# A change to a kernel

A Trainium2 kernel in Tile. Each change is traced through the code before it is run; then its result is given, and at the end why.

## The inputs

From the reference program:

~~~python
D_MODEL = 1024
BATCH = 1
SEQ = 256
DEPTH = 2
N_A_LAYERS = DEPTH // 2
N_B_LAYERS = DEPTH - N_A_LAYERS
HEAD_DIM = 64
SB_HEADS = D_MODEL // HEAD_DIM
SWA_Q_HEADS = D_MODEL // HEAD_DIM
SWA_KV_HEADS = 4
SWA_GROUP = SWA_Q_HEADS // SWA_KV_HEADS
WINDOW = 128
Q_BLOCK = 128
D_FF = 2816
ROPE_THETA = 10000.0
RMS_EPS = 1e-6
FFN_RES_SCALE = 0.5
kernel_name = "yoco_stickbreak_swa_sink_macaron"
_drawn_inputs = setup_inputs
def setup_inputs(seed: int = 0) -> dict:
    key = jax.random.key(seed)
    ks = jax.random.split(key, 20)
    f32 = jnp.float32
    def w(k, shape, fan_in):
        return jax.random.normal(k, shape, f32) * (fan_in ** -0.5)
    def gain(k, shape):
        return 1.0 + 0.02 * jax.random.normal(k, shape, f32)
    return {
        "x": jax.random.normal(ks[0], (BATCH, SEQ, D_MODEL), f32),
        "ffn1_norm": gain(ks[1], (DEPTH, D_MODEL)),
        "ffn1_w_in": w(ks[2], (DEPTH, D_MODEL, 2 * D_FF), D_MODEL),
        "ffn1_w_out": w(ks[3], (DEPTH, D_FF, D_MODEL), D_FF),
        "mix_norm": gain(ks[4], (DEPTH, D_MODEL)),
        "ffn2_norm": gain(ks[5], (DEPTH, D_MODEL)),
        "ffn2_w_in": w(ks[6], (DEPTH, D_MODEL, 2 * D_FF), D_MODEL),
        "ffn2_w_out": w(ks[7], (DEPTH, D_FF, D_MODEL), D_FF),
        "sb_w_qkv": w(ks[8], (N_A_LAYERS, D_MODEL, 3 * SB_HEADS * HEAD_DIM), D_MODEL),
        "sb_w_o": w(ks[9], (N_A_LAYERS, SB_HEADS * HEAD_DIM, D_MODEL), SB_HEADS * HEAD_DIM),
        "kv_norm": gain(ks[10], (D_MODEL,)),
        "kv_w": w(ks[11], (D_MODEL, 2 * SWA_KV_HEADS * HEAD_DIM), D_MODEL),
        "swa_w_q": w(ks[12], (N_B_LAYERS, D_MODEL, SWA_Q_HEADS * HEAD_DIM), D_MODEL),
        "swa_sinks": 0.5 * jax.random.normal(ks[13], (N_B_LAYERS, SWA_Q_HEADS), f32),
        "swa_w_o": w(ks[14], (N_B_LAYERS, SWA_Q_HEADS * HEAD_DIM, D_MODEL), SWA_Q_HEADS * HEAD_DIM),
        "final_norm": gain(ks[15], (D_MODEL,)),
    }
def setup_inputs(seed=0):
    import zlib
    import numpy as np
    out = dict(_drawn_inputs(seed))
    spreads = {}
    factors = {'ffn1_norm': 4.679,
     'mix_norm': 4.036,
     'ffn2_norm': 5.643,
     'kv_norm': 8.0,
     'swa_sinks': 31.089,
     'final_norm': 8.177}
    for name, (base, spread) in spreads.items():
        noise = np.random.default_rng([zlib.crc32(name.encode()), seed]).standard_normal(out[name].shape)
        drawn = base * np.exp(spread * noise) if base else spread * noise
        out[name] = __import__('jax').numpy.asarray(drawn.astype(out[name].dtype))
    for name, factor in factors.items():
        out[name] = (out[name] * factor).astype(out[name].dtype)
    return out
~~~

## The kernel

This version passes the check below. Parts that the changes do not touch are left out, as marked.

~~~python
from contextlib import ExitStack
import concourse.bass as bass
import concourse.tile as tile
from concourse import bass_utils, mybir
from concourse.masks import make_identity
from concourse._compat import with_exitstack
F32 = mybir.dt.float32
F32R = mybir.dt.float32r
BF16 = mybir.dt.bfloat16
AF = mybir.ActivationFunctionType
ALU = mybir.AluOpType
AX = mybir.AxisListType
P = 128
D = 1024
KD = D // P
NT = 2
S = NT * P
DFF = 2816
KF = DFF // P
HD = 64
H = 16
# ... lines 22 to 42 stand in the diff
    tc: tile.TileContext,
    x, ffn1_norm, ffn1_w_in, ffn1_w_out, mix_norm, ffn2_norm, ffn2_w_in, ffn2_w_out,
    sb_w_qkv, sb_w_o, kv_norm, kv_w, swa_w_q, swa_sinks, swa_w_o, final_norm,
    rope, out,
):
    nc = tc.nc
    PE, ACT, DVE, POOL = nc.tensor, nc.scalar, nc.vector, nc.gpsimd
# ... lines 50 to 52 left out
    const = sb("const", 1)
    hpool = sb("hpool", 1)
    npool = sb("npool", 2)
    xtp = sb("xtp", 1)
    rawp = sb("rawp", RAWS)
    pairp = sb("pairp", PAIRS)
    kvp = sb("kvp", 1)
    psum = sb("psum", 3, space=bass.MemoryType.PSUM)
    def bank(name):
        return psum.tile([P, 512], F32, name=name, tag="bank", bufs=6)
    def tp(name):
        return psum.tile([P, 512], F32, name=name, tag="tp", bufs=2)
    class Weave:
        def __init__(self):
            self.time, self.chains, self.inside, self.critical = 0.0, [], False, 0
# ... lines 68 to 74 left out
        def step(self, c):
# ... lines 76 to 81 left out
        def start(self, gen):
            c = [self.time, gen]
            self.chains.append(c)
            self.step(c)
            return c
        def wait_for(self, cond):
            while not cond():
                c = min(self.chains, key=lambda c: c[0])
                self.time = max(self.time, c[0])
                self.step(c)
                if not self.inside:
                    stream.pump()
        def wait(self, *cs):
            self.wait_for(lambda: not any(c in self.chains for c in cs))
        def until(self, *cs):
            while any(c in self.chains for c in cs):
                yield 200
    class Stream:
        def __init__(self):
            self.plan, self.tiles = [], []
            self.loads, self.taken, self.free = 0, 0, [0.0] * PAIRS
            self.work, self.next, self.hold = None, 0.0, False
        def add(self, src, a, b, uses):
            self.plan.append((src, a, b, uses))
        def load(self, most=1000):
            while self.loads < most and self.loads < len(self.plan) and self.loads < len(self.tiles) + RAWS - (self.work is not None):
                src, a, b, uses = self.plan[self.loads]
# ... lines 109 to 117 stand in the diff
            raw, a, b, uses = self.plan[n]
            hi = pairp.tile([P, a, b], F32R, name="w_hi", tag="hi")
            lo = pairp.tile([P, a, b], F32R, name="w_lo", tag="lo")
            self.tiles.append([hi, lo, uses])
            if raw is None:
# ... lines 123 to 128 stand in the diff
                    eng.tensor_sub(out=l_[:, prev], in0=r[:, prev], in1=h_[:, prev].bitcast(F32))
                if i < a * b:
                    prev = slice(i, i + PIECE)
                    ACT.copy(out=h_[:, prev], in_=r[:, prev])
                    yield
        def piece(self, now=True):
            if self.work is None:
                if not self.free or len(self.tiles) == len(self.plan) or (not now and self.free[0] > weave.time):
                    return False
                self.free.pop(0)
                self.load()
                self.work = self.split(len(self.tiles))
            try:
                next(self.work)
            except StopIteration:
                self.work = None
                self.load()
            return True
# ... lines 147 to 150 left out
        def take(self):
            n = self.taken
            self.taken += 1
            while len(self.tiles) <= n or (len(self.tiles) == n + 1 and self.work is not None):
                assert self.piece(), "no room for the next weight tile"
            return self.tiles[n]
        def used(self, tile_):
            tile_[2] -= 1
# ... lines 159 to 177 stand in the diff
    POOL.tensor_copy(out=identb, in_=ident)
    mhalf = const.tile([P, 1], F32, name="mhalf")
    POOL.memset(mhalf, -0.5)
    def triangle(name, base, sign, value, dt):
        f = const.tile([P, P], F32, name=name + "_f", tag="tri_f", bufs=2)
        POOL.memset(f, 0.0)
        POOL.affine_select(out=f, in_=f, compare_op=ALU.is_ge, fill=value, base=base,
                           pattern=[[-sign, P]], channel_multiplier=sign)
        m = const.tile([P, P], dt, name=name)
        POOL.tensor_copy(out=m, in_=f)
# ... lines 188 to 191 left out
    for i, (base, sign) in enumerate(((-1, -1), (0, 1))):
        POOL.affine_select(out=mask_win[:, i * P:(i + 1) * P], in_=mask_win[:, i * P:(i + 1) * P],
                           compare_op=ALU.is_ge, fill=NEG, base=base, pattern=[[-sign, P]],
                           channel_multiplier=sign)
    ntri = triangle("ntri", -1, -1, -1.0, F32R)
    onesf = const.tile([P, P], F32, name="onesf", tag="tri_f", bufs=2)
    POOL.memset(onesf, -1.0)
    nones = const.tile([P, P], F32R, name="nones")
# ... lines 200 to 225 stand in the diff
    def transposes(ps, srcs):
        for i, src in enumerate(srcs):
            PE.transpose(out=ps[:, i * P:(i + 1) * P], in_=src, identity=ident)
# ... lines 229 to 242 stand in the diff
            mm(ps, *pair, first and i == 0, last and i == 2)
        stream.used(w)
        cols(ps.shape[-1], 3)
    def new_xT(pool, name):
        return (pool.tile([P, KD, S], F32R, name=name + "_h", bufs=1),
                pool.tile([P, KD, S], F32R, name=name + "_l", bufs=1))
# ... lines 249 to 285 stand in the diff
        plan512(wv, 2 * D)
        for g in range(4):
            if g == 3:
                plan512(wv, 2 * D + 512)
            plan256(wv, 256 * g)
            plan256(wv, D + 256 * g)
        plan_out(sb_w_o[0])
        plan_ffn(ffn2_w_in[0], ffn2_w_out[0])
        stream.add(None, KD, S, 2 * KD)
        plan_ffn(ffn1_w_in[1], ffn1_w_out[1], lambda: plan512(by_k(kv_w), 0))
# ... lines 296 to 335 stand in the diff
                for j in range(2):
                    for k in ks[-2:]:
                        mms(t, k, (j,))
                    done[t].append(j)
# ... lines 340 to 387 stand in the diff
            vs = v(i)
            mm(ops[rs, i * S:(i + 1) * S], vs[0], w[:, i * S:(i + 1) * S], i == 0, False)
            mm(ops[rs, i * S + P:(i + 1) * S], vs[1], w[:, 512 + i * P:512 + (i + 1) * P], False, i == 1)
            cols(384, 4)
    def two(ap):
# ... lines 393 to 409 stand in the diff
            n = 2 * g + par
# ... lines 411 to 418 stand in the diff
                mm(z1[:, i * P:(i + 1) * P], kT[rs, i, P:S], qT[rs, i, P:S], i == 0, False)
            mm(two(z0)[:, :, 0:P], identb, twice(mask_sb), False, False)
            mm(two(z1[:, 0:S]), identb, twice(mask_sb), False, True)
            cols(768, 4)
# ... lines 423 to 434 left out
            sh = pool.tile([P, 768], F32R, name="sp_h")
            sl = pool.tile([P, 768], F32R, name="sp_l")
# ... lines 437 to 439 left out
            for s_ in (sh, sl):
                mm(z0, ntri, s_[:, 0:512], False, False)
                mm(two(z0)[:, :, P:S], nones, two(s_[:, 512:768]), False, s_ is sl)
                mm(z1[:, 0:S], ntri, s_[:, 512:768], False, s_ is sl)
# ... lines 444 to 454 stand in the diff
            av(ops[g], par, e, lambda i: [v[t][:, (4 * g + 2 * i + par) * HD:(4 * g + 2 * i + par + 1) * HD]
# ... lines 456 to 461 stand in the diff
        for g in range(4):
            if g == 3:
                values(1)
            pair = (stream.take(), stream.take())
            qT = pool.tile([P, 2, S], F32, name="qT")
# ... lines 467 to 475 stand in the diff
        return chains
    def delayed(ns, gen):
        yield ns
        yield from gen
    def rotary(dst, tmp, src, t, table, nh):
        cos = rp[:, t, table].unsqueeze(1).to_broadcast([P, nh, HD])
        sin = rp[:, t, table + 1].unsqueeze(1).to_broadcast([P, nh, HD])
        DVE.tensor_mul(out=tmp[:, :, 0:32], in0=src[:, :, 32:64], in1=sin[:, :, 0:32])
        DVE.tensor_mul(out=tmp[:, :, 32:64], in0=src[:, :, 0:32], in1=sin[:, :, 32:64])
        DVE.tensor_mul(out=dst, in0=src, in1=cos)
# ... lines 486 to 529 stand in the diff
            ACT.copy(out=qT[:, 4 * j:4 * j + 4, t * P:(t + 1) * P], in_=quarters(tps))
            yield Y_QT[1]
        ops = [None] * 4
        pts = {}
        def heads(g, par, qs):
            n = 2 * g + par
            yield from weave.until(*qs)
# ... lines 537 to 542 stand in the diff
            for i in range(2):
                mm(z1[:, i * P:(i + 1) * P], qT[rs, 2 * g + i, 0:P], kT_s[rs, g, 0:P], i == 0, False)
            cols(768, 4)
            heads_ = [4 * g + 2 * i + par for i in range(2)]
# ... lines 547 to 549 left out
            views += [(2 + i, z1[:, i * P:(i + 1) * P], e[:, 512 + i * P:512 + (i + 1) * P], mask_win[:, P:S])
                      for i in range(2)]
            for i, src, dst, mask in views:
# ... lines 553 to 558 stand in the diff
            sk = sinks[:, heads_[0]:heads_[1] + 1:2].unsqueeze(1).to_broadcast([P, 2, 2])
            DVE.tensor_tensor(out=two(es), in0=sk, in1=two(m), op=ALU.subtract)
            yield Y_B[0]
# ... lines 562 to 565 left out
            yield Y_B[1]
            DVE.tensor_add(out=sm, in0=sm, in1=es)
            DVE.reciprocal(out=sm, in_=sm)
# ... lines 569 to 574 stand in the diff
                k0, k1 = slice(i * S, i * S + P), slice(i * S + P, (i + 1) * S)
                PE.transpose(out=pt[0][:, k0], in_=e[:, q0], identity=ident)
                PE.transpose(out=pt[0][:, k1], in_=e[:, k0], identity=ident)
                PE.transpose(out=pt[1][:, i * P:(i + 1) * P], in_=e[:, k1], identity=ident)
                cols(768)
# ... lines 580 to 603 stand in the diff
                chains[-1] = weave.start(delayed(Y_UB[j] * (n % 4), heads(n // 2, n % 2, (qs[j, 0], qs[j, 1]))))
        return chains
    def phase(fn, bufs=2):
        with tc.tile_pool(name="phase", bufs=bufs, reuse_waits="tile") as pool:
            return fn(pool)
    def one(pool, name):
# ... lines 610 to 671 stand in the diff
def _rope():
    import numpy as np
    half = HD // 2
# ... lines 675 to 679 left out
def kernel(**inputs):
# ... lines 681 to 688 left out
    for name, a in given:
        a = _np.ascontiguousarray(a)
        arrays[f"in_{name}_dram"] = a
        args.append(nc.dram_tensor(f"in_{name}_dram", a.shape, _mybir.dt.from_np(a.dtype), kind="ExternalInput").ap())
    for i, (shape, dtype) in enumerate(_OUTS):
        dt = _mybir.dt.from_np(_np.dtype(dtype))
        args.append(nc.dram_tensor(f"out_{i}_dram", shape, dt, kind="ExternalOutput").ap())
# ... lines 696 to 699 left out
~~~

## The check

Each version is built for the chip and then run in the instruction-level simulator with its race detector on. The run must end, and the outputs must be finite and agree with the reference within bounds. A version can fail by a data race, a semaphore race, a deadlock, NaN or inf, wrong values, a read of memory that it has not written, or a refusal by the build. The simulator fills memory that was never written with NaN and refuses most reads of bytes that still belong to an earlier tile. Tile gives a tile its slot at its first write; tiles of one tag take their slots in the order in which the code first writes them, while other ready work may be reordered; a deadlock over slots is found when the kernel is built.

## Change 1, to the kernel above

~~~diff
--- before.py
+++ after.py
@@ -22,21 +22,34 @@
 KVH = 4
 EPS = 1e-6
 NEG = -1.0e30
-FIRST_X = [(0, 0), (0, 1), (1, 0), (1, 1), (0, 2), (1, 2), (0, 3), (1, 3)]
-Y_X1 = 2500
-Y_A = 3600, 3900, 2600
-Y_FREE, Y_KV = 800, 1500
-Y_UA, Y_UB, Y_QK, G_TP = 5000, (4500, 4500), 1000, 2
-Y_QT, Y_KT, Y_O = (3500, 1200), 3500, 2500
-Y_HT = 3500
-Y_INTO = 5000, 5000
-Y_B = 1700, 2600, 2200, 1800
-Y_SQ, Y_POW, Y_XN, Y_XT = 1400, 800, (900, 400), 1600
-FIRST = [(0, 0), (0, 1), (0, 2), (1, 0), (1, 1), (0, 3), (1, 2), (1, 3)]
-PAIRS, RAWS, PIECE, EVERY, SOLO = 5, 3, 512, 1000, 4
-TAIL = 6
-ORDER_FFN = [(t, [k]) for k in range(KF - TAIL) for t in range(NT)] + [(t, list(range(KF - TAIL, KF))) for t in range(NT)]
-ORDER_O = [(0, [0, 1, 2, 3, 4, 5]), (1, [0, 1]), (0, [6, 7]), (1, [2, 3, 4, 5, 6, 7])]
+Y_A = (3600, 3900, 3100)
+Y_FREE = 900
+Y_KV = 700
+Y_UA = 4100
+Y_UB = (4500, 4500)
+Y_QK = 1000
+G_TP = 3
+Y_QT = (4000, 1200)
+Y_KT = 3500
+Y_O = 3700
+Y_INTO = 2000
+Y_B = (1700, 2300, 2200, 1500)
+Y_ST = (600, 600, 1200)
+Y_SG = (700, 600)
+Y_SQ0 = 300
+Y_SQ = 1700
+Y_POW = 500
+Y_NAT = (3000, 2500)
+PAIRS = 5
+RAWS = 3
+PIECE = 512
+EVERY = 1000
+SOLO = 0
+TAIL = 4
+ORDER_O = [((0, 1, 2, 3), (0, 1, 2, 3, 4, 5)), ((4, 5, 6, 7), (0, 1, 2, 3, 4, 5))]
+TAIL_N = 8
+N_KV = 1
+ORDER_FFN = [(t, [k]) for k in range(KF - TAIL_N) for t in range(NT)] + [(t, list(range(KF - TAIL_N, KF))) for t in range(NT)]
 @with_exitstack
 def kernel_body(
     ctx: ExitStack,
@@ -109,9 +122,11 @@
                 raw = None
                 if src is not None:
                     raw = rawp.tile([P, a, b], F32, name="raw", tag="raw")
-                    step = a if self.loads else 1
-                    for i in range(0, a, step):
-                        nc.sync.dma_start(out=raw[:, i:i + step], in_=src[:, i:i + step])
+                    if self.loads == 1:
+                        for i in range(0, a, 2):
+                            nc.sync.dma_start(out=raw[:, i:i + 2], in_=src[:, i:i + 2])
+                    elif self.loads:
+                        nc.sync.dma_start(out=raw, in_=src)
                 self.plan[self.loads] = (raw, a, b, uses)
                 self.loads += 1
         def split(self, n):
@@ -123,6 +138,13 @@
                 return
             r, h_, l_ = [w.rearrange("p a b -> p (a b)") for w in (raw, hi, lo)]
             prev = None
+            if n == 0:
+                for i in range(0, a * b, PIECE):
+                    now = slice(i, i + PIECE)
+                    ACT.copy(out=h_[:, now], in_=r[:, now])
+                    POOL.tensor_sub(out=l_[:, now], in0=r[:, now], in1=h_[:, now].bitcast(F32))
+                    yield
+                return
             for i in range(0, a * b + PIECE, PIECE):
                 if prev:
                     eng = POOL if i == PIECE and n >= SOLO and not weave.critical else DVE
@@ -159,19 +181,33 @@
             if tile_[2] == 0:
                 self.free.append(weave.time + Y_FREE)
     weave, stream = Weave(), Stream()
-    held = []
+    busy = [0]
+    def room(n):
+        return busy[0] + n <= 6
+    def grab(n):
+        while not room(n):
+            yield 200
+        busy[0] += n
     def mm(ps, lhsT, rhs, start, stop):
         PE.matmul(ps, lhsT=lhsT, rhs=rhs, start=start, stop=stop, skip_group_check=True)
     def cols(n, passes=1):
         weave.spend(passes * max(n, 256) / 2.4)
-    def gain(vec):
-        g = npool.tile([P, D], F32, name="gain", tag="gain")
-        nc.sync.dma_start(out=g, in_=vec.unsqueeze(0).to_broadcast([P, D]))
-        return g
-    h = [hpool.tile([P, D], F32, name=f"h{t}") for t in range(NT)]
-    nc.sync.dma_start(out=h[0], in_=x[0, 0:P, :])
-    g_first = npool.tile([P, D], F32, name="gain", tag="gain")
-    nc.sync.dma_start(out=g_first, in_=ffn1_norm[0].unsqueeze(0).to_broadcast([P, D]))
+    hT = hpool.tile([P, KD, S], F32, name="hT")
+    hN = hpool.tile([P, NT, D], F32, name="hN")
+    grow = const.tile([64, P], F32, name="grow")
+    gcol = const.tile([P, 64], F32, name="gcol")
+    norms = [(ffn1_norm, 16), (mix_norm, 16), (ffn2_norm, 16), (kv_norm, 8)]
+    def gain_rows(i):
+        vec, n = norms[i]
+        src = vec.rearrange("l (m p) -> (l m) p", p=P) if n == 16 else vec.rearrange("(m p) -> m p", p=P)
+        nc.sync.dma_start(out=grow[16 * i:16 * i + n, :], in_=src)
+    def gain(i, layer=0):
+        return gcol[:, 16 * i + 8 * layer:16 * i + 8 * layer + 8]
+    xs = x[0].rearrange("(t p) d -> p t d", p=P)
+    def load_x(c):
+        nc.sync.dma_start(out=hN[:, :, 256 * c:256 * c + 256], in_=xs[:, :, 256 * c:256 * c + 256])
+    gain_rows(0)
+    load_x(0)
     ident = const.tile([P, P], F32, name="ident")
     make_identity(nc, ident)
     identb = const.tile([P, P], BF16, name="identb")
@@ -200,26 +236,51 @@
     POOL.tensor_copy(out=nones, in_=onesf)
     def half(j):
         return slice(j * 512, (j + 1) * 512)
-    def square(t, j, ssq):
-        junk = npool.tile([P, 512], BF16, name="junk", tag="junk", bufs=1)
-        ACT.activation(out=junk, in_=h[t][:, half(j)], func=AF.Square, scale=1.0 / 32.0,
-                       accum_out=ssq[:, j:j + 1])
-    def weight(t, j, hg, g):
-        DVE.tensor_mul(out=hg[:, half(j)], in0=h[t][:, half(j)], in1=g[:, half(j)])
-    def new_stats():
-        return (npool.tile([P, 2], F32, name="ssq", tag="ssq", bufs=4),
-                npool.tile([P, D], F32, name="xn", tag="xn"))
-    def root(ssq):
-        base = npool.tile([P, 1], F32, name="base", tag="base", bufs=4)
-        DVE.scalar_tensor_tensor(out=base, in0=ssq[:, 0:1], scalar=EPS, in1=ssq[:, 1:2],
-                                 op0=ALU.add, op1=ALU.add)
-        rstd = npool.tile([P, 1], F32, name="rstd", tag="rstd", bufs=4)
-        POOL.tensor_tensor(out=rstd, in0=base, in1=mhalf, op=ALU.pow)
-        return rstd
-    def scaled(hg, rstd):
-        for j in range(2):
-            DVE.tensor_scalar(out=hg[:, half(j)], in0=hg[:, half(j)], scalar1=rstd, scalar2=None, op0=ALU.mult)
-        return hg
+    class Norm:
+        def __init__(self, xT_, g):
+            self.xh, self.xl = xT_
+            self.g, self.seen, self.made = g, 0, [None] * KD
+            self.acc = npool.tile([P, S], F32, name="sq_acc", tag="sq_acc")
+            self.rb = npool.tile([P, S], F32, name="rb", tag="rb")
+            self.rs, self.root = None, None
+        def part(self, k):
+            scaled_parts(self.xh, self.xl, self.g, k)
+            self.square(k)
+        def square(self, k):
+            sq = self.acc
+            if self.seen:
+                sq = npool.tile([P, S], F32, name="sq", tag="sq", bufs=3)
+            ACT.activation(out=sq, in_=hT[:, k], func=AF.Square, scale=1.0 / 32.0)
+            if self.seen:
+                POOL.tensor_add(out=self.acc, in0=self.acc, in1=sq)
+            self.seen += 1
+            if self.seen == KD:
+                self.root = weave.start(self.roots())
+        def roots(self):
+            yield Y_ST[0]
+            sh = npool.tile([P, S], F32R, name="sq_h", tag="sq_h", bufs=1)
+            sl = npool.tile([P, S], F32R, name="sq_l", tag="sq_l", bufs=1)
+            split_to(sh, sl, self.acc)
+            yield Y_ST[1]
+            ps = bank("mean")
+            for s_ in (sh, sl):
+                mm(ps[:, 0:S], nones, s_, s_ is sh, s_ is sl)
+                cols(S)
+            DVE.tensor_scalar(out=self.rb, in0=ps[:, 0:S], scalar1=-1.0, scalar2=EPS, op0=ALU.mult, op1=ALU.add)
+            POOL.tensor_tensor(out=self.rb, in0=self.rb, in1=mhalf.to_broadcast([P, S]), op=ALU.pow)
+            yield Y_ST[2]
+        def rows(self):
+            if self.rs is None:
+                self.rs = npool.tile([P, NT], F32, name="rs", tag="rs")
+                for t in range(NT):
+                    junk = npool.tile([P, P], F32, name="junk", tag="junk", bufs=1)
+                    DVE.tensor_tensor_reduce(out=junk, in0=self.rb[:, t * P:(t + 1) * P], in1=ident, scale=1.0,
+                                             scalar=0.0, op0=ALU.mult, op1=ALU.add, accum_out=self.rs[:, t:t + 1])
+            return self.rs
+    def scaled_parts(xh, xl, g, k):
+        ACT.mul(out=xh[:, k], in_=hT[:, k], mul=g[:, k:k + 1])
+        DVE.scalar_tensor_tensor(out=xl[:, k], in0=hT[:, k], scalar=g[:, k:k + 1], in1=xh[:, k].bitcast(F32),
+                                 op0=ALU.mult, op1=ALU.subtract)
     def split_to(hi, lo, src):
         ACT.copy(out=hi, in_=src)
         DVE.tensor_sub(out=lo, in0=src, in1=hi.bitcast(F32))
@@ -229,14 +290,6 @@
             cols(P)
     def quarters(ps):
         return ps.rearrange("p (a b) -> p a b", a=4)
-    def transposed(t, xn, xh, xl):
-        ts_ = slice(t * P, (t + 1) * P)
-        for j in range(2):
-            yield Y_XN[j]
-            ps = tp("xT_ps")
-            transposes(ps, [xn[:, k * P:(k + 1) * P] for k in range(4 * j, 4 * j + 4)])
-            split_to(xh[:, 4 * j:4 * j + 4, ts_], xl[:, 4 * j:4 * j + 4, ts_], quarters(ps))
-        yield Y_XT
     def mm3(ps, w, k, sl, xh, xl, first, last, stand):
         for i, (wp, xp) in enumerate(((w[0], xh), (w[1], xh), (w[0], xl))):
             pair = (wp[:, k, sl], xp) if stand else (xp, wp[:, k, sl])
@@ -249,37 +302,35 @@
     def by_k(w):
         return w.rearrange("(k p) n -> p k n", p=P)
     every = slice(None)
-    def dense512(ps, t, xT_, w):
+    def dense512(ps, t, xT_, made, w):
         xh, xl = xT_
         ts_ = slice(t * P, (t + 1) * P)
         for k in range(KD):
-            if isinstance(w, dict) and k // 4 not in w:
-                continue
+            weave.wait(made[k])
             mm3(ps, w[k // 4], k % 4, every, xh[:, k, ts_], xl[:, k, ts_], k == 0, k == KD - 1, False)
-    def dense_T(ps, pair, fs, xT_):
-        xh, xl = xT_
-        for j, w in enumerate(pair):
-            for k in range(KD):
-                mm3(ps[:, j * S:(j + 1) * S], w, k, fs, xh[:, k], xl[:, k], j == 0 and k == 0, k == KD - 1, True)
+    def dense_T(ps, pair, fs, norm, by_k=False):
+        jk = [(j, k) for j in range(2) for k in range(KD)]
+        for j, k in sorted(jk, key=lambda x: x[1]) if by_k else jk:
+            weave.wait(norm.made[k])
+            mm3(ps[:, j * S:(j + 1) * S], pair[j], k, fs, norm.xh[:, k], norm.xl[:, k],
+                j == 0 and k == 0, k == KD - 1, True)
     def plan512(wv, c):
         for i in range(2):
             stream.add(wv[:, 4 * i:4 * i + 4, c:c + 512], 4, 512, 8)
     def plan256(wv, c):
         stream.add(wv[:, :, c:c + 256], KD, 256, 16)
-    def plan_out(w):
+    def plan_out(w, uses=16):
         wv = by_k(w)
         for k in range(0, wv.shape[1], 2):
-            stream.add(wv[:, k:k + 2, :], 2, D, 8)
-    def plan_ffn(w_in, w_out, then=None):
+            stream.add(wv[:, k:k + 2, :], 2, D, uses)
+    def plan_ffn(w_in, w_out, then=None, uses=16):
         wv = by_k(w_in)
-        plan512(wv, 0)
-        plan512(wv, DFF)
-        if then:
-            then()
-        for c in range(512, DFF, 256):
+        for n, c in enumerate(range(0, DFF, 256)):
+            if n == N_KV and then:
+                then()
             plan256(wv, c)
             plan256(wv, DFF + c)
-        plan_out(w_out)
+        plan_out(w_out, uses)
     def plan_all():
         plan_ffn(ffn1_w_in[0], ffn1_w_out[0])
         wv = by_k(sb_w_qkv[0])
@@ -296,40 +347,76 @@
         plan512(by_k(swa_w_q[0]), 0)
         plan512(by_k(swa_w_q[0]), 512)
         plan_out(swa_w_o[0])
-        plan_ffn(ffn2_w_in[1], ffn2_w_out[1])
-    def out_proj(ah, al, nk, scale, g, then, order, ready=None):
+        plan_ffn(ffn2_w_in[1], ffn2_w_out[1], uses=8)
+    def out_proj(ah, al, nk, scale, norm, order, ready):
+        acc, wt = {}, {}
+        def mms(k, m):
+            if k not in wt:
+                wt[k] = wt[k + 1] = stream.take()
+            weave.wait(*ready(k))
+            if m // 2 not in acc:
+                weave.wait_for(lambda: room(1))
+                busy[0] += 1
+                acc[m // 2] = bank(f"acc{m // 2}")
+            mm3(acc[m // 2][:, m % 2 * S:(m % 2 + 1) * S], wt[k], k % 2, slice(m * P, (m + 1) * P),
+                ah[:, k], al[:, k], k == 0 and m % 2 == 0, k == nk - 1, True)
+        def finish(m):
+            DVE.scalar_tensor_tensor(out=hT[:, m], in0=acc[m // 2][:, m % 2 * S:(m % 2 + 1) * S], scalar=scale,
+                                     in1=hT[:, m], op0=ALU.mult, op1=ALU.add)
+            busy[0] -= m % 2
+            norm.part(m)
+            return
+            yield
+        for ms, ks in order:
+            for k in ks:
+                for m in ms:
+                    mms(k, m)
+        for m in range(KD):
+            for k in range(ks[-1] + 1, nk):
+                mms(k, m)
+            norm.made[m] = weave.start(finish(m))
+        return norm
+    def out_last(ah, al, scale, g):
         acc, done = [None, None], [[], []]
         wt = {}
+        hg = [hT.rearrange("p k s -> p (k s)")[:, t * D:(t + 1) * D] for t in range(NT)]
         def mms(t, k, halves=(0, 1)):
             if k not in wt:
                 wt[k] = wt[k + 1] = stream.take()
-            if ready:
-                weave.wait(*ready(k))
             if acc[t] is None:
-                weave.wait_for(lambda: len(held) < 2)
                 acc[t] = [bank(f"acc{t}{j}") for j in range(2)]
             ts_ = slice(t * P, (t + 1) * P)
             for j in halves:
-                ns = slice(j * 512, (j + 1) * 512)
-                mm3(acc[t][j], wt[k], k % 2, ns, ah[:, k, ts_], al[:, k, ts_], k == 0, k == nk - 1, False)
+                mm3(acc[t][j], wt[k], k % 2, half(j), ah[:, k, ts_], al[:, k, ts_], k == 0, k == KF - 1, False)
         def finish(t):
-            ssq, hg = new_stats()
+            ssq = npool.tile([P, 2], F32, name="ssq", tag="ssq")
             for j in range(2):
                 while j not in done[t]:
                     yield 50
-                DVE.scalar_tensor_tensor(out=h[t][:, half(j)], in0=acc[t][j], scalar=scale,
-                                         in1=h[t][:, half(j)], op0=ALU.mult, op1=ALU.add)
-                square(t, j, ssq)
-                weight(t, j, hg, g)
+                hs = hN[:, t, half(j)]
+                DVE.scalar_tensor_tensor(out=hs, in0=acc[t][j], scalar=scale, in1=hs, op0=ALU.mult, op1=ALU.add)
+                sq = npool.tile([P, 512], BF16, name="sq_n", tag="sq", bufs=3)
+                ACT.activation(out=sq, in_=hs, func=AF.Square, scale=1.0 / 32.0, accum_out=ssq[:, j:j + 1])
+                DVE.tensor_mul(out=hg[t][:, half(j)], in0=hs, in1=g[:, half(j)])
                 weave.critical = 1
             yield Y_SQ
-            rstd = root(ssq)
+            base = npool.tile([P, 1], F32, name="base", tag="base")
+            DVE.scalar_tensor_tensor(out=base, in0=ssq[:, 0:1], scalar=EPS, in1=ssq[:, 1:2],
+                                     op0=ALU.add, op1=ALU.add)
+            rstd = npool.tile([P, 1], F32, name="rstd", tag="rstd")
+            POOL.tensor_tensor(out=rstd, in0=base, in1=mhalf, op=ALU.pow)
             weave.critical = 0
             yield Y_POW
-            yield from then(t, hg, rstd)
+            for j in range(2):
+                hs = hg[t][:, half(j)]
+                if j == 0:
+                    DVE.tensor_scalar(out=hs, in0=hs, scalar1=rstd, scalar2=None, op0=ALU.mult)
+                else:
+                    ACT.mul(out=hs, in_=hs, mul=rstd)
+                nc.sync.dma_start(out=out[0, t * P:(t + 1) * P, half(j)], in_=hs)
         chains = []
-        for t, ks in order:
-            last = ks[-1] == nk - 1
+        for t, ks in ORDER_FFN:
+            last = ks[-1] == KF - 1
             for k in ks[:-2] if last else ks:
                 mms(t, k)
             if last:
@@ -340,48 +427,44 @@
                     if j == 0:
                         chains.append(weave.start(finish(t)))
         return chains
-    def ffn(pool, made, g, out_then, first=FIRST, then=None):
-        hh = pool.tile([P, KF, S], F32R, name="hT_h")
-        hl = pool.tile([P, KF, S], F32R, name="hT_l")
-        gu = []
-        def act(t, ps):
-            ts_ = slice(t * P, (t + 1) * P)
-            sg = pool.tile([P, 512], F32, name="sg0", tag="sg0", bufs=1)
-            ACT.activation(out=sg, in_=ps[0], func=AF.Silu)
-            DVE.tensor_mul(out=sg, in0=sg, in1=ps[1])
-            yield Y_HT
-            tps = tp("hT_ps")
-            transposes(tps, [sg[:, i * P:(i + 1) * P] for i in range(4)])
-            split_to(hh[:, 0:4, ts_], hl[:, 0:4, ts_], quarters(tps))
+    def ffn(pool, norm, then=None, first=None):
+        hh = pool.tile([P, KF, S], F32R, name="aT_h")
+        hl = pool.tile([P, KF, S], F32R, name="aT_l")
         def act_T(f, ps):
-            sg = pool.tile([P, S], F32, name="sg", tag="sg", bufs=2)
-            ACT.activation(out=sg, in_=ps[:, 0:S], func=AF.Silu)
-            DVE.tensor_mul(out=sg, in0=sg, in1=ps[:, S:2 * S])
-            yield 1000
-            split_to(hh[:, f], hl[:, f], sg)
-            yield 1000
-        ps = [None, None]
-        for t, q in first:
-            weave.wait(made[t])
-            if ps[t] is None:
-                ps[t] = [bank("gu") for _ in range(2)]
-            if t == 0:
-                gu.append(stream.take())
-            dense512(ps[t][q // 2], t, xT, {q % 2: gu[q]})
-            if q == 3:
-                c = weave.start(act(t, ps[t]))
-        if then:
-            then()
-        for i in range(512, DFF, 256):
-            pair = (stream.take(), stream.take())
+            yield from weave.until(norm.root)
+            sg = pool.tile([P, 2 * S], F32, name="sg", tag="sg", bufs=2)
+            DVE.tensor_mul(out=two(sg), in0=two(ps), in1=norm.rb.unsqueeze(1).to_broadcast([P, 2, S]))
+            ACT.activation(out=sg[:, 0:S], in_=sg[:, 0:S], func=AF.Silu)
+            yield Y_SG[0]
+            POOL.tensor_mul(out=sg[:, 0:S], in0=sg[:, 0:S], in1=sg[:, S:2 * S])
+            yield Y_SG[1]
+            split_to(hh[:, f], hl[:, f], sg[:, 0:S])
+            yield 700
+        for n in range(KF // 2):
+            if n == N_KV and then:
+                then()
+            ps = [None, None]
+            if n or first is None:
+                pair = [stream.take(), stream.take()]
+            else:
+                ps = [bank("gu_ps") for _ in range(2)]
+                pair = []
+                for j in range(2):
+                    for k in range(KD):
+                        if j == 0:
+                            first(k)
+                        if k == 0:
+                            pair.append(stream.tiles[0] if j == 0 else stream.take())
+                        for b in range(2):
+                            mm3(ps[b][:, j * S:(j + 1) * S], pair[j], k, slice(b * P, (b + 1) * P), norm.xh[:, k],
+                                norm.xl[:, k], j == 0 and k == 0, k == KD - 1, True)
             for b in range(2):
-                ps = tp("gu_ps")
-                dense_T(ps, pair, slice(b * P, (b + 1) * P), xT)
-                c = weave.start(act_T(i // P + b, ps))
-        return out_proj(hh, hl, KF, 0.5, g, out_then, ORDER_FFN, lambda k: [c] if k == KF - 1 else [])
+                if ps[b] is None:
+                    ps[b] = tp("gu_ps")
+                    dense_T(ps[b], pair, slice(b * P, (b + 1) * P), norm, n + b == 0)
+                c = weave.start(act_T(2 * n + b, ps[b]))
+        return hh, hl, lambda k: [c] if k == KF - 1 else []
     xT = new_xT(xtp, "xT")
-    def to_xT(t, hg, rstd):
-        yield from transposed(t, scaled(hg, rstd), *xT)
     def av(ops, par, w, v):
         rs = slice(par * HD, (par + 1) * HD)
         for i in range(2):
@@ -393,17 +476,19 @@
         return ap.rearrange("p (i q) -> p i q", i=2)
     def twice(m):
         return m.unsqueeze(1).to_broadcast([P, 2, P])
-    def stick_breaking(pool, oh, ol, made):
-        v = [pool.tile([P, D], F32, name=f"v{t}", bufs=1) for t in range(NT)]
+    def stick_breaking(pool, oh, ol, norm):
+        v = [hN[:, t] for t in range(NT)]
         table = []
+        def value(j, t, ps):
+            yield from weave.until(norm.root)
+            ACT.mul(out=v[t][:, 512 * j:512 * (j + 1)], in_=ps, mul=norm.rows()[:, t:t + 1])
+            have.append(j)
         def values(j):
             w = [stream.take(), stream.take()]
             for t in range(NT):
-                weave.wait(made[t])
                 ps = bank("v_ps") if j == 0 else tp("v_ps")
-                dense512(ps, t, xT, w)
-                ACT.copy(out=v[t][:, 512 * j:512 * (j + 1)], in_=ps)
-            have.append(j)
+                dense512(ps, t, xT, norm.made, w)
+                weave.start(value(j, t, ps))
         ops = [None] * 4
         have = []
         def heads(g, par, qT, kT):
@@ -411,8 +496,8 @@
             if n >= 2:
                 yield from weave.until(chains[n - 2])
             rs = slice(par * HD, (par + 1) * HD)
+            yield from grab(2)
             z0, z1 = bank("z0"), bank("z1")
-            held.append(n)
             for i in range(2):
                 mm(z0[:, i * S:(i + 1) * S], kT[rs, i, 0:P], qT[rs, i, :], i == 0, False)
             for i in range(2):
@@ -444,11 +529,13 @@
                 cols(1024)
             for zp, ep in parts:
                 ACT.activation(out=ep, in_=zp, func=AF.Exp)
-            held.remove(n)
+            busy[0] -= 2
             yield Y_A[2]
-            while len(have) <= g // 2:
+            while len(have) < 2 * (g // 2 + 1):
                 yield 200
             if par == 0:
+                if g < 3:
+                    yield from grab(1)
                 ops[g] = (bank if g < 3 else tp)("o_ps")
             else:
                 yield from weave.until(chains[n - 1])
@@ -456,6 +543,7 @@
                                           for t in range(NT)])
             if par == 1:
                 split_to(oh[:, 2 * g:2 * g + 2], ol[:, 2 * g:2 * g + 2], two(ops[g]))
+                busy[0] -= g < 3
                 yield Y_O
         chains = []
         values(0)
@@ -467,9 +555,11 @@
             kT = pool.tile([P, 2, S], F32, name="kT")
             for b in range(2):
                 ps = tp("qk_ps")
-                dense_T(ps, pair, slice(b * P, (b + 1) * P), xT)
-                ACT.mul(out=qT[:, b], in_=ps[:, 0:S], mul=0.125)
-                DVE.tensor_copy(out=kT[:, b], in_=ps[:, S:2 * S])
+                dense_T(ps, pair, slice(b * P, (b + 1) * P), norm)
+                weave.wait(norm.root)
+                DVE.scalar_tensor_tensor(out=qT[:, b], in0=ps[:, 0:S], scalar=0.125, in1=norm.rb,
+                                         op0=ALU.mult, op1=ALU.mult)
+                DVE.tensor_mul(out=kT[:, b], in0=ps[:, S:2 * S], in1=norm.rb)
             for par in range(2):
                 chains.append(None)
                 chains[-1] = weave.start(delayed(Y_QK + Y_UA * par, heads(g, par, qT, kT)))
@@ -486,44 +576,48 @@
         DVE.tensor_add(out=dst, in0=dst, in1=tmp)
     kT_s = kvp.tile([P, KVH, S], F32, name="kT_s")
     v_s = kvp.tile([P, NT, KVH * HD], F32, name="v_s")
-    def shared_kv(g, rs, made):
+    def shared_kv(g, norm):
         xkv = stream.take()
-        def into(t):
-            yield from weave.until(*made)
-            hg = new_stats()[1]
-            for j in range(2):
-                weight(t, j, hg, g)
-            scaled(hg, rs[t])
-            yield Y_KV
-            yield from transposed(t, hg, *xkv[0:2])
-        mine = [weave.start(delayed(Y_INTO[0] + Y_INTO[1] * t, into(t))) for t in range(NT)]
+        def into():
+            yield Y_INTO
+            for k in range(KD):
+                scaled_parts(*xkv[0:2], g, k)
+                yield Y_KV
         def keys(t, ps):
-            ACT.copy(out=v_s[:, t], in_=ps[:, 256:512])
-            room = npool.tile([P, D], F32, name="kr", tag="xn")
+            yield from weave.until(norm.root)
+            rs = norm.rows()[:, t:t + 1]
+            ACT.mul(out=v_s[:, t], in_=ps[:, 256:512], mul=rs)
+            room = hN[:, t]
             kr = room[:, 0:512].rearrange("p (n a d) -> p n a d", n=KVH, a=2)
-            tmp = room[:, 512:768].rearrange("p (n d) -> p n d", n=KVH)
-            rotary(kr[:, :, 0, :], tmp, ps[:, 0:256].rearrange("p (n d) -> p n d", n=KVH), t, 0, KVH)
+            tmp, k_ = [room[:, c:c + 256].rearrange("p (n d) -> p n d", n=KVH) for c in (512, 768)]
+            ACT.mul(out=room[:, 768:1024], in_=ps[:, 0:256], mul=rs)
+            yield 700
+            rotary(kr[:, :, 0, :], tmp, k_, t, 0, KVH)
             DVE.tensor_copy(out=kr[:, :, 1, :], in_=kr[:, :, 0, :])
             yield Y_KT
             tps = tp("kT_ps")
             transposes(tps, [kr[:, g].rearrange("p a d -> p (a d)") for g in range(KVH)])
             ACT.copy(out=kT_s[:, :, t * P:(t + 1) * P], in_=quarters(tps))
-        def run():
+        mine = weave.start(into())
+        def products():
             w = [stream.take(), stream.take()]
+            weave.wait(mine)
             for t in range(NT):
-                weave.wait(mine[t])
                 ps = tp("kv_ps")
-                dense512(ps, t, xkv[0:2], w)
+                dense512(ps, t, xkv[0:2], norm.made, w)
                 for _ in range(KD):
                     stream.used(xkv)
                 weave.start(keys(t, ps))
-        return run
-    def sliding_window(pool, oh, ol, made):
+        return products
+    def sliding_window(pool, oh, ol, norm):
         qT = pool.tile([P, KD, S], F32, name="qT_s", bufs=1)
         def queries(j, t, ps):
             qr = pool.tile([P, 8, HD], F32, name="qr")
-            tmp = pool.tile([P, 8, HD], F32, name="qr_t")
-            rotary(qr, tmp, ps.rearrange("p (n d) -> p n d", n=8), t, 2, 8)
+            tmp = pool.tile([P, 8, HD], F32, name="qr_t", bufs=1)
+            q_ = pool.tile([P, 8, HD], F32, name="q_", bufs=1)
+            yield from weave.until(norm.root)
+            ACT.mul(out=q_.rearrange("p n d -> p (n d)"), in_=ps, mul=norm.rows()[:, t:t + 1])
+            rotary(qr, tmp, q_, t, 2, 8)
             yield Y_QT[0]
             tps = tp("qT_ps")
             transposes(tps, [qr[:, 2 * i:2 * i + 2].rearrange("p a d -> p (a d)") for i in range(4)])
@@ -537,6 +631,7 @@
             while n >= 3 and n - 3 not in pts:
                 yield 200
             rs = slice(par * HD, (par + 1) * HD)
+            yield from grab(2)
             z0, z1 = bank("zs0"), bank("zs1")
             for i in range(2):
                 mm(z0[:, i * S:(i + 1) * S], qT[rs, 2 * g + i, P:S], kT_s[rs, g, :], i == 0, False)
@@ -553,6 +648,7 @@
                 DVE.tensor_tensor_reduce(out=dst, in0=src, in1=mask, scale=1.0,
                                          scalar=sinks[:, heads_[i % 2]:heads_[i % 2] + 1],
                                          op0=ALU.add, op1=ALU.max, accum_out=m[:, i:i + 1])
+            busy[0] -= 2
             nm = pool.tile([P, 4], F32, name="nm", bufs=4)
             DVE.tensor_scalar(out=nm, in0=m, scalar1=-1.0, scalar2=None, op0=ALU.mult)
             es = pool.tile([P, 4], F32, name="es", bufs=4)
@@ -569,6 +665,7 @@
             for i, src, dst, mask in views:
                 DVE.tensor_scalar(out=dst, in0=dst, scalar1=sm[:, i:i + 1], scalar2=None, op0=ALU.mult)
             yield Y_B[2]
+            yield from grab(2)
             pt = [bank(f"pt{i}") for i in range(2)]
             for i in range(2):
                 q0 = slice(512 + i * P, 512 + (i + 1) * P)
@@ -580,24 +677,27 @@
             w = pool.tile([P, 768], F32, name="ws")
             ACT.copy(out=w[:, 0:512], in_=pt[0])
             DVE.tensor_copy(out=w[:, 512:768], in_=pt[1][:, 0:S])
+            busy[0] -= 2
             pts[n] = True
             yield Y_B[3]
             if par == 0:
+                if g < G_TP:
+                    yield from grab(1)
                 ops[g] = (bank if g < G_TP else tp)("os_ps")
             else:
                 yield from weave.until(chains[n - 1])
             av(ops[g], par, w, lambda i: [v_s[:, t, g * HD:(g + 1) * HD] for t in range(NT)])
             if par == 1:
                 split_to(oh[:, 2 * g:2 * g + 2], ol[:, 2 * g:2 * g + 2], two(ops[g]))
+                busy[0] -= g < G_TP
                 yield Y_O
         qs = {}
         chains = []
         for j in range(2):
             w = [stream.take(), stream.take()]
             for t in range(NT):
-                weave.wait(made[t])
                 ps = bank("q_ps") if j == 0 else tp("q_ps")
-                dense512(ps, t, xT, w)
+                dense512(ps, t, xT, norm.made, w)
                 qs[j, t] = weave.start(queries(j, t, ps))
             for n in range(4 * j, 4 * j + 4):
                 chains.append(None)
@@ -610,62 +710,84 @@
         return pool.tile([P, KD, S], F32R, name=name, bufs=1)
     plan_all()
     stream.load(1)
-    nc.sync.dma_start(out=h[1], in_=x[0, P:S, :])
+    w0 = by_k(ffn1_w_in[0])
+    for c in range(4):
+        if c:
+            load_x(c)
+        nc.sync.dma_start(out=stream.plan[0][0][:, 2 * c:2 * c + 2], in_=w0[:, 2 * c:2 * c + 2, 0:256])
     stream.load()
-    def start(t):
-        ssq, hg = new_stats()
-        for j in range(2):
-            square(t, j, ssq)
-        rstd = root(ssq)
-        for j in range(2):
-            weight(t, j, hg, g_first)
-        yield from to_xT(t, hg, rstd)
+    def gains(n):
+        ps = tp("gain_ps")
+        PE.transpose(out=ps[:, 0:n], in_=grow[0:n, :], identity=ident[0:n, 0:n])
+        DVE.tensor_copy(out=gcol[:, 0:n], in_=ps[:, 0:n])
+    norm = Norm(xT, gain(0))
+    begun = []
+    def begin(k):
+        c = (k + 1) // 2
+        if c in begun or c == 4:
+            return
+        begun.append(c)
+        stream.piece()
+        ps = tp("x_ps")
+        ks = (2 * c, 2 * c + 1)
+        transposes(ps, [hN[:, t, k * P:(k + 1) * P] for k in ks for t in range(NT)])
+        if c == 0:
+            gains(16)
+        DVE.tensor_copy(out=hT[:, 2 * c:2 * c + 2], in_=two(ps))
+        for k in ks:
+            scaled_parts(norm.xh, norm.xl, norm.g, k)
+            norm.made[k] = None
+        if c == 3:
+            stream.taken = 1
+            stream.hold = False
+            weave.start(squares())
+    def squares():
+        for k in range(KD):
+            yield Y_SQ0
+            norm.square(k)
     stream.hold = True
-    made = [weave.start(start(0))]
-    for _ in range(2):
-        stream.piece()
-    weave.wait(made[0])
-    stream.hold = False
-    made.append(weave.start(delayed(Y_X1, start(1))))
     sinks = const.tile([P, H], F32, name="sinks")
     rp = const.tile([P, NT, 4, HD], F32, name="rp")
-    def ffn1_a(pool):
-        return ffn(pool, made, gain(mix_norm[0]), to_xT, FIRST_X)
-    made = phase(ffn1_a, 1)
+    for i in range(1, 4):
+        gain_rows(i)
     nc.sync.dma_start(out=sinks, in_=swa_sinks[0].unsqueeze(0).to_broadcast([P, H]))
     nc.sync.dma_start(out=rp, in_=rope.rearrange("(t p) c d -> p t c d", p=P))
-    def mix_a(pool):
-        oh, ol = one(pool, "o_h"), one(pool, "o_l")
-        g = gain(ffn2_norm[0])
-        chains = stick_breaking(pool, oh, ol, made)
-        return out_proj(oh, ol, KD, 1.0, g, to_xT, ORDER_O, lambda k: chains[2 * (k // 2):2 * (k // 2) + 2])
-    made = phase(mix_a)
-    g_ffn, g_kv = gain(ffn1_norm[1]), gain(kv_norm)
-    rs = {}
-    def after_a(t, hg, rstd):
-        rs[t] = rstd
-        yield from to_xT(t, hg, rstd)
-    made = phase(lambda pool: ffn(pool, made, g_ffn, after_a), 1)
-    run_kv = shared_kv(g_kv, rs, made)
-    g_mix = gain(mix_norm[1])
-    made = phase(lambda pool: ffn(pool, made, g_mix, to_xT, then=run_kv), 1)
-    def mix_b(pool):
-        oh, ol = one(pool, "o_h"), one(pool, "o_l")
-        g = gain(ffn2_norm[1])
-        chains = sliding_window(pool, oh, ol, made)
-        return out_proj(oh, ol, KD, 1.0, g, to_xT, ORDER_O, lambda k: chains[2 * (k // 2):2 * (k // 2) + 2])
-    made = phase(mix_b)
-    g_fin = gain(final_norm)
-    def finish(t, hg, rstd):
-        for j in range(2):
-            if j == 0:
-                DVE.tensor_scalar(out=hg[:, half(j)], in0=hg[:, half(j)], scalar1=rstd, scalar2=None, op0=ALU.mult)
-            else:
-                ACT.mul(out=hg[:, half(j)], in_=hg[:, half(j)], mul=rstd)
-            nc.sync.dma_start(out=out[0, t * P:(t + 1) * P, half(j)], in_=hg[:, half(j)])
-        return
-        yield
-    weave.wait(*phase(lambda pool: ffn(pool, made, g_fin, finish), 1))
+    def ffn_phase(norm, g, then=None, first=None):
+        def run(pool):
+            hh, hl, ready = ffn(pool, norm, then, first)
+            if first:
+                gains(56)
+            return out_proj(hh, hl, KF, 0.5, Norm(xT, g), [(range(KD), range(KF - TAIL))], ready)
+        return phase(run, 1)
+    def mix_phase(norm, mix, g):
+        def run(pool):
+            oh, ol = one(pool, "o_h"), one(pool, "o_l")
+            chains = mix(pool, oh, ol, norm)
+            return out_proj(oh, ol, KD, 1.0, Norm(xT, g), ORDER_O, lambda k: chains[2 * (k // 2):2 * (k // 2) + 2])
+        return phase(run)
+    norm = ffn_phase(norm, gain(1), first=begin)
+    norm = mix_phase(norm, stick_breaking, gain(2))
+    norm = ffn_phase(norm, gain(0, 1))
+    norm = ffn_phase(norm, gain(1, 1), then=shared_kv(gain(3), norm))
+    norm = mix_phase(norm, sliding_window, gain(2, 1))
+    def last_phase(pool):
+        g_fin = kT_s.rearrange("p g s -> p (g s)")
+        nc.sync.dma_start(out=g_fin, in_=final_norm.unsqueeze(0).to_broadcast([P, D]))
+        def natural():
+            yield Y_NAT[0]
+            for t in range(NT):
+                for j in range(2):
+                    ps = bank("h_ps")
+                    transposes(ps, [hT[:, k, t * P:(t + 1) * P] for k in range(4 * j, 4 * j + 4)])
+                    ACT.copy(out=hN[:, t, half(j)], in_=ps)
+                    yield Y_NAT[1]
+        def begin_natural():
+            nat.append(weave.start(natural()))
+        nat = []
+        hh, hl, ready = ffn(pool, norm, begin_natural)
+        weave.wait(*nat, *ready(KF - 1))
+        weave.wait(*out_last(hh, hl, 0.5, g_fin))
+    phase(last_phase, 1)
 _INS = ['x', 'ffn1_norm', 'ffn1_w_in', 'ffn1_w_out', 'mix_norm', 'ffn2_norm', 'ffn2_w_in', 'ffn2_w_out',
         'sb_w_qkv', 'sb_w_o', 'kv_norm', 'kv_w', 'swa_w_q', 'swa_sinks', 'swa_w_o', 'final_norm']
 _OUTS = [((1, S, D), 'float32')]
~~~

### Trace

1. Hunks in order.
 - Constants: `PAIRS`, `RAWS`, `PIECE` keep 5, 3, 512; `SOLO` 0; `TAIL` 4, `TAIL_N` 8; new `ORDER_O`, `N_KV`, `G_TP` 3.
 - `load`/`split`: tile 0 gets its DMAs elsewhere and its own four-piece split.
 - `busy`/`room`/`grab` replace `held`; residual `hT` [P,8,256], `hN` [P,2,1024], gain columns `grow`/`gcol`.
 - `Norm`: tags sq_acc, rb, sq, sq_h, sq_l, rs, junk; bank "mean".
 - `dense512`, `dense_T`, plans, `out_proj` (transposed result), `out_last`.
 - `ffn`, attention bodies, shared kv, start, last phase.

2. Start. `stream.load(1)` makes raw 0 with no DMA (`self.loads` is 0, so both branches are skipped). Are its bytes written? The c loop writes `[:, 2 * c:2 * c + 2]` for c=0..3, all 8 rows. Raw 1 is written in steps of 2, raw 2 whole. `begin` maps k=0→c 0, 1→1, 3→2, 5→3, 7→4 (return). Each c runs one `piece()`, 512 elements = k 2c, 2c+1. At k=0, `first(0)` comes before `stream.tiles[0]`, so the tile exists; k=2 and 3 come from c=1, called at k=1. After c=3, `taken = 1`, and the j=1 `take()` gets tile 1. Uses: 8 k × 2 b = 16, as `plan256` says.

3. `begin`'s transposes: sources (k0,t0),(k0,t1),(k1,t0),(k1,t1) fill 512 columns, and `two(ps)` is [P,2,256], matching `hT[:, 2c:2c+2]`. They read columns 256c..256c+255 of `hN`, exactly what `load_x(c)` writes. x_ps and gain_ps together take the two tp slots; both are read before the next x_ps.

4. Gains. `gains(16)` reads grow rows 0..15, written by `gain_rows(0)`. `gains(56)` reads 0..55; `gain_rows(1..3)` write 16..31, 32..47, 48..55. Rows 56..63 are never read. Columns 16i+8·layer agree with the row layout. gcol 16..55 is first read in `out_proj`, after `gains(56)`. Closed.

5. Mean. `sq` is (h/32)², summed on POOL over 8 k into `acc`; `nones` (-1) sums the partitions, giving minus the mean; `scalar1=-1.0, scalar2=EPS` restores it; the pow gives rstd in every row of `rb`. POOL reads SBUF only; DVE reads the PSUM. `rows()` multiplies `rb` by `ident` and adds, picking rb[p, tP+p]: right. Deferred scaling is legal since rstd is one factor per token, along the free dim in the transposed layouts and per partition in v, k, q.

6. Can `until(norm.root)` see None? In later phases `finish(7)` sets it at once, before any consumer. In the first ffn, `squares` needs 8 × 300 = 2400; from c=3 the remaining mm3 calls are 3×2 + 8×2 = 22 at 320 each = 7040 before `act_T(0)` starts. The roots chain adds 600+600+1200, ending near 4800. `rb` is therefore emitted before it is read. `begin` and `squares` name the outer `norm`, which is reassigned only after this phase returns.

7. `out_proj` accumulation. At k=0, m=0: start true clears the bank's bits; m=1 follows with start false on the other 256 columns, so it overwrites clear bits. m=2, 3 do the same in the next bank. By the Trainium skill's PSUM page, the first start clears the whole 2 KiB bank over the quadrants written, and disjoint columns then work; no second start reaches the bank. m=7, k=21 ends the last. DVE reads columns 0:256 between PE writes to 256:512; Tile orders same-bank pairs. Use counts: 2 k × 8 m = 16; last layer 2 k × 2 t × 2 halves = 8, with `uses=8`.

8. Weight slots. FFN tail k=18..21 holds 2 tiles. Mix holds 3 over k=0..5. `out_last` holds 4 over k=14..21; five exist. xkv takes one: its uses 2·KD = 16, spent as 8 × 2. Its plan position matches the `take` in `shared_kv`; kv weights are taken at n==1, where the plan adds them. Closed.

9. Bank deadlock? z holders release before asking for an output bank. After chains 0 and 1 finish: acc 2 + ops[1] + ops[2] = 4, leaving 2 for z or pt. The m=4..7 group starts after chains 0..5, so acc 4 + z 2 = 6. g=3 outputs use tp. Counts balance: +2/-2, +1/-1 for g<3, acc +4 and -1 at odd m. Uncounted v_ps and q_ps (2) plus mean (1) live before heads start: v_ps and q_ps wait only on root, and the heads wait on queries, or on root plus `Y_QK`. In the last phase h_ps goes one at a time and `nat` is waited for before the accs. tp in later ffns: the third tp tile comes 10240 after the first, whose read needs root, done at about 2400. No cycle.

10. `have` now gains two entries per j: g=0,1 need 2; g=2,3 need 4, supplied by `values(1)` when g==3. Chain 4 waits holding no bank, and the main code reaches that call. Closed.

11. Reuse. `hN` holds x, then v, then key scratch (512+256+256=1024 columns), then the residual from `natural`; each is fully written before its reads. `kT_s` becomes `g_fin` in the last phase, emitted after sliding-window reads. `hg` overwrites `hT` only after `nat` is waited for. xkv's `into` reads `hT` before the phase's `out_proj` changes it: `products` waits for `mine` at n==1. xT is rewritten by `part` after all readers of the old norm have been emitted. All ordered by Tile.

12. ffn readiness: only f=21's chain is waited for. act_T(20) takes 2000 and starts 5120 before dense 21 ends, so it is emitted. Output order follows k.

13. Space, per partition. h 8192→16384. npool 17792 → 2048+2048+3072+1024+1024+512+256 = 9984. grow and gcol +768. Net +1152. ffn phase: 45056+2048+2048 = 49152 before, 45056+4096 = 49152 now, so the ffn total becomes 50304 on the old base. The old mix_a had 16384+8192(v)+8192+12288+6144(e) = 51200 already, on the reading that the unseen `e` is fp32 in two buffers as `av` needs. It shrinks by 8192 now; mix_b's `q_` is paid for by `bufs=1` on qr_t. The new peak is not above the old. PSUM is still 6+2.

14. Operands. One PSUM input per DVE op in `act_T`, qT and kT; two-SBUF-input ops all start at partition 0, so the vector page's quadrant hang does not apply. `sq` carries 1024 bytes in both forms. `by_k` as a flag shadows the helper only inside `dense_T`. `room` in `keys` is local. Weave's `step` is left out; the nested start of roots is its caller's last act, so the printed lines expose no harm.

15. No fault found. The riskiest new access is the read of `rb` by `act_T` in the first phase, closed by `yield from weave.until(norm.root)` with root set near 2400 against 7040. Remaining risk is the slot accounting around unseen weave lines. The forecast is a pass.

Verdict before the run: it passes the check (chance of passing: 83 in 100).

### Result

The version passed the check.

## Why change 1 passed

A near version deadlocked:

~~~text
DeadlockException: Deadlock detected!
Tile z0_3416 (needed by I-3418, InstMatmult from kernel.py::186) is waiting for a slot of tag 'bank' of pool 'psum' (bufs=6); all of that tag's slots are held by acc0_3345, acc1_3346, acc2_3347, acc3_3348, z0_3364, z1_3365.
Tile raw_3492 (needed by I-3493, InstDMACopy from kernel.py::129) is waiting for a slot of tag 'raw' (without tag= or offset=, a tile's tag is its name) of pool 'rawp' (bufs=3); all of that tag's slots are held by raw_3258, raw_3356, raw_3430.
If the tiles on a line above must be live at the same time, raise bufs= for their tag or give some of them another tag.
[cut]
~~~

From that version to this one (the hunks that bear on the fault; 6 others are left out):

~~~diff
--- before.py
+++ after.py
@@ -47,5 +47,5 @@
 SOLO = 0
 TAIL = 4
-TAIL_O = 2
+ORDER_O = [((0, 1, 2, 3), (0, 1, 2, 3, 4, 5)), ((4, 5, 6, 7), (0, 1, 2, 3, 4, 5))]
 TAIL_N = 8
 N_KV = 1
@@ -182,5 +182,11 @@
                 self.free.append(weave.time + Y_FREE)
     weave, stream = Weave(), Stream()
-    held = []
+    busy = [0]
+    def room(n):
+        return busy[0] + n <= 6
+    def grab(n):
+        while not room(n):
+            yield 200
+        busy[0] += n
     def mm(ps, lhsT, rhs, start, stop):
         PE.matmul(ps, lhsT=lhsT, rhs=rhs, start=start, stop=stop, skip_group_check=True)
@@ -343,13 +349,14 @@
         plan_out(swa_w_o[0])
         plan_ffn(ffn2_w_in[1], ffn2_w_out[1], uses=8)
-    def out_proj(ah, al, nk, scale, norm, tail, ready):
-        weave.wait(*ready(0))
-        weave.wait_for(lambda: len(held) < 2)
-        acc = [bank(f"acc{i}") for i in range(KD // 2)]
-        wt = {}
+    def out_proj(ah, al, nk, scale, norm, order, ready):
+        acc, wt = {}, {}
         def mms(k, m):
             if k not in wt:
                 wt[k] = wt[k + 1] = stream.take()
             weave.wait(*ready(k))
+            if m // 2 not in acc:
+                weave.wait_for(lambda: room(1))
+                busy[0] += 1
+                acc[m // 2] = bank(f"acc{m // 2}")
             mm3(acc[m // 2][:, m % 2 * S:(m % 2 + 1) * S], wt[k], k % 2, slice(m * P, (m + 1) * P),
                 ah[:, k], al[:, k], k == 0 and m % 2 == 0, k == nk - 1, True)
@@ -357,12 +364,14 @@
             DVE.scalar_tensor_tensor(out=hT[:, m], in0=acc[m // 2][:, m % 2 * S:(m % 2 + 1) * S], scalar=scale,
                                      in1=hT[:, m], op0=ALU.mult, op1=ALU.add)
+            busy[0] -= m % 2
             norm.part(m)
             return
             yield
-        for k in range(nk - tail):
-            for m in range(KD):
-                mms(k, m)
+        for ms, ks in order:
+            for k in ks:
+                for m in ms:
+                    mms(k, m)
         for m in range(KD):
-            for k in range(nk - tail, nk):
+            for k in range(ks[-1] + 1, nk):
                 mms(k, m)
             norm.made[m] = weave.start(finish(m))
@@ -488,6 +497,6 @@
                 yield from weave.until(chains[n - 2])
             rs = slice(par * HD, (par + 1) * HD)
+            yield from grab(2)
             z0, z1 = bank("z0"), bank("z1")
-            held.append(n)
             for i in range(2):
                 mm(z0[:, i * S:(i + 1) * S], kT[rs, i, 0:P], qT[rs, i, :], i == 0, False)
@@ -521,9 +530,11 @@
             for zp, ep in parts:
                 ACT.activation(out=ep, in_=zp, func=AF.Exp)
-            held.remove(n)
+            busy[0] -= 2
             yield Y_A[2]
             while len(have) < 2 * (g // 2 + 1):
                 yield 200
             if par == 0:
+                if g < 3:
+                    yield from grab(1)
                 ops[g] = (bank if g < 3 else tp)("o_ps")
             else:
@@ -533,4 +544,5 @@
             if par == 1:
                 split_to(oh[:, 2 * g:2 * g + 2], ol[:, 2 * g:2 * g + 2], two(ops[g]))
+                busy[0] -= g < 3
                 yield Y_O
         chains = []
@@ -745,5 +764,5 @@
             oh, ol = one(pool, "o_h"), one(pool, "o_l")
             chains = mix(pool, oh, ol, norm)
-            return out_proj(oh, ol, KD, 1.0, Norm(xT, g), TAIL_O, lambda k: chains[2 * (k // 2):2 * (k // 2) + 2])
+            return out_proj(oh, ol, KD, 1.0, Norm(xT, g), ORDER_O, lambda k: chains[2 * (k // 2):2 * (k // 2) + 2])
         return phase(run)
     norm = ffn_phase(norm, gain(1), first=begin)
~~~

The tightest place is the six-slot `bank` tag in `mix_phase`, where `out_proj` accumulators share slots with the heads' `z0`, `z1` and `o_ps`. The message gives the limit: a tile of this tag needs one of `bufs=6` slots, and all were held. A slot comes back only after its holder's last access.

In the near version `held` made only `out_proj` wait (`len(held) < 2`). No head ever waited on it, and the tiles of `acc = [bank(f"acc{i}") ...]` took four slots, since all four are first written in the k=0 round. The message shows `acc0_3345` to `acc3_3348` plus `z0_3364`, `z1_3365`, with `z0_3416` waiting. Likely the later head's matmul stood on PE ahead of instructions that the earlier z pair or the accumulators still needed. The `raw_3492` line is likely a consequence.

Here `while not room(n)` delays the emission of `z0`, `z1`, `o_ps` and `pt` until `busy[0] + n <= 6`. `busy[0] -= 2` follows the emitted last reader (for `z0` and `z1` the Exp in `stick_breaking` and the `tensor_tensor_reduce` in `sliding_window`, the copies for `pt`), so the count falls only when a release is already in program order. Accumulators arrive singly through `room(1)`, and `ORDER_O` opens only two before the chains behind k=0..5 finish: 2 + `ops[1]` + `ops[2]` = 4, leaving a z pair. Later 4 accumulators + 2 = 6 still fits.

The trace in hindsight. The forecast was right. Step 9 decided it: it counted 2 accumulators plus `ops[1]` and `ops[2]`, then 4 + 2 = 6, and checked that each count is returned. Recounted, these hold, as do 22 × 320 = 7040 in step 6 and 9984 and +1152 in step 13. Steps 6, 9 and 14 rested on left-out `Weave` lines, and step 13 on an unseen `e` tile. The pass settles the doubts about slots, space and the nested start of `roots` for the build and simulator; the chip was not run.

To carry over. When accumulators and interleaved chains share one tag's slots, check that every counted user waits before its first write, that the count drops only after the last reader is emitted, and that long-lived tiles leave enough slots for the chains they wait on.
